# A change to a kernel

A Trainium2 kernel in raw Bass. Each change is traced through the code before it is run; then its result is given, and at the end why.

## The inputs

From the reference program:

~~~python
D_MODEL = 1024
BATCH = 1
SEQ = 1024
DEPTH = 1
DEC_BATCH = 8
DEC_SEQ = 8
PAST_LEN = 256
PAGE_SIZE = 128
BRANCH_W = D_MODEL // 2
GLA_H = 4
GLA_DK = BRANCH_W // (2 * GLA_H)
GLA_DV = BRANCH_W // GLA_H
GLA_LR = 16
GLA_TAU = 16.0
GLA_CHUNK = 64
FOX_HD = 64
FOX_H = BRANCH_W // FOX_HD
FOX_QBLK = 128
CONV_D = BRANCH_W
CONV_W = 3
N_BRANCH = 3
N_EXPERTS = 16
N_GROUPS = 4
EXP_PER_GROUP = N_EXPERTS // N_GROUPS
TOP_K = 2
D_EXPERT = D_MODEL // 4
LN_EPS = 1e-5
DEEPNORM_ALPHA = (2 * DEPTH) ** 0.25
DEEPNORM_BETA = (8 * DEPTH) ** -0.25
IN_SPLITS = (
    ('gla_q', GLA_H * GLA_DK), ('gla_k', GLA_H * GLA_DK), ('gla_v', GLA_H * GLA_DV),
    ('gla_a', GLA_LR), ('gla_r', GLA_H * GLA_DV),
    ('fox_q', FOX_H * FOX_HD), ('fox_k', FOX_H * FOX_HD), ('fox_v', FOX_H * FOX_HD),
    ('fox_f', FOX_H),
    ('conv_b', CONV_D), ('conv_c', CONV_D), ('conv_h', CONV_D),
    ('gate', N_BRANCH * D_MODEL),
)
D_IN = sum(n for _, n in IN_SPLITS)
~~~

The reference program's inputs, by name, type and shape:

~~~text
x_prompt: float32 [1, 1024, 1024]
x_sample: float32 [8, 8, 1024]
cache_fox_k: float32 [1, 20, 128, 8, 64]
cache_fox_v: float32 [1, 20, 128, 8, 64]
cache_fox_logf: float32 [1, 20, 128, 8]
state_gla: float32 [1, 8, 4, 64, 128]
state_conv: float32 [1, 8, 2, 512]
page_table: int32 [8, 2]
w_in: float32 [1, 1024, 7704]
w_gla_a2: float32 [1, 16, 256]
b_gla_a: float32 [1, 256]
gla_norm_g: float32 [1, 512]
b_fox_f: float32 [1, 8]
conv_w: float32 [1, 3, 512]
w_branch: float32 [1, 3, 512, 1024]
w_out: float32 [1, 1024, 1024]
ln1_g: float32 [1, 1024]
ln1_b: float32 [1, 1024]
w_router: float32 [1024, 16]
b_router: float32 [16]
w_e_gate: float32 [1, 16, 1024, 256]
w_e_up: float32 [1, 16, 1024, 256]
w_e_down: float32 [1, 16, 256, 1024]
ln2_g: float32 [1, 1024]
ln2_b: float32 [1, 1024]
~~~

## The kernel

This version passes the check below. Parts that the changes do not touch are left out, as marked.

~~~python
from contextlib import ExitStack
import concourse.bass as bass
import numpy as np
from concourse import mybir
F32 = mybir.dt.float32
F32R = mybir.dt.float32r
I32 = mybir.dt.int32
U32 = mybir.dt.uint32
BF16 = mybir.dt.bfloat16
ALU = mybir.AluOpType
ACT = mybir.ActivationFunctionType
X = mybir.AxisListType.X
D = 1024
KC = D // 128
SEQ = 1024
DB, DT = 8, 8
TOK = SEQ + DB * DT
BW = 512
H_GLA, DK, DV = 4, 64, 128
LR = 16
H_FOX, HD = 8, 64
# ... lines 22 to 24 left out
NE, NG, EPG = 16, 4, 4
# ... lines 26 to 28 left out
NT = 9
# ... lines 30 to 35 left out
    def __init__(self, eng, sem, start=0):
        self.eng, self.sem, self.n = eng, sem, start
# ... lines 38 to 44 left out
    last = [n for n in nums if n + 1 not in nums]
    for a, b in zip(first, last):
        eng.sem_clear(range(a, b + 1))
def clear(nc, sems):
    with nc.Block() as block:
        @block.sync
        def _(eng):
            clear_sems(eng, sems)
def f32(ap):
    return ap.bitcast(F32)
class Shared:
    pass
# ... lines 57 to 69 left out
def stage_front(nc, sh):
    NCH = SEQ // CHUNK
    RW, RH, RO = 2, 4, 4
# ... lines 73 to 95 left out
    def quarters(p, i):
# ... lines 97 to 112 left out
    with ExitStack() as ctx:
        def sb(name, shape, dt=F32):
            return ctx.enter_context(nc.sbuf_tensor("fr_" + name, shape, dt))
        def sem(name):
            return sh.sem("fr_" + name)
# ... lines 118 to 120 left out
        S = sh.slab_raw[:, RW * W1:RW * W1 + 4 * 2 * DV].rearrange("p (b n) -> p b n", b=4)
        wide = sb("wide", [128, 4 * NT * DV + 5 * TOK])
# ... lines 123 to 150 left out
        (const, pool_s, cleared, x_tr, x_head, x_tail, w_head, w_tail, unit_mm, s_out, b2_mm, b2_free,
         c_in, act_s, dve_s, sp_ready, lf_ready, c_ready, lf_out, z_ready, b_ready, e12, e3, e4,
         k_ready, q_ready, att_mm, att_ready, kt_out, ds_mm, s_ready, o_mm, o_out, dss_mm, s0_new, kes_ready,
         sg_ready, ss_ready, root_ready, on_ready, oh_ready, ol_ready, st_ready) = (sem(n) for n in (
             "const", "pool_s", "cleared", "x_tr", "x_head", "x_tail", "w_head", "w_tail", "unit_mm", "s_out",
             "b2_mm", "b2_free", "c_in", "act_s", "dve_s", "sp_ready", "lf_ready", "c_ready",
             "lf_out", "z_ready", "b_ready", "e12", "e3", "e4", "k_ready", "q_ready", "att_mm", "att_ready",
             "kt_out", "ds_mm", "s_ready", "o_mm", "o_out", "dss_mm", "s0_new", "kes_ready", "sg_ready",
             "ss_ready", "root_ready", "on_ready", "oh_ready", "ol_ready", "st_ready"))
        c_st, sm_st, state_in, gla_st, state_st = (sh.dma_sem("fr_" + n) for n in ("c_st", "sm_st", "state_in", "gla_st", "state_st"))
        o_st = [sh.dma_sem(f"fr_o_st{i}") for i in range(RO)]
        x_in, w_in = ([sem(f"{n}{i}") for i in range(m)] for n, m in (("x_in", NT), ("w_in", RW)))
        unit_free = [sem(f"unit_free{i}") for i in range(2)]
# ... lines 164 to 169 stand in the diff
        sh.front.gla_st, sh.front.c_st, sh.front.s0_new, sh.front.o_out = (gla_st, 16 * 8), (c_st, 32), (s0_new, 8), (o_out, 2 * NT)
        def unit_bank(n):
            kind, i, g = units[n]
            if kind == "v":
# ... lines 174 to 181 left out
        def _(eng):
# ... lines 183 to 188 left out
            for m, n in ((mask, 128), (mask_s, 64)):
                f = T[0:n, 0, 0:n]
                ch(eng.memset(f, 1.0))
                ch(eng.affine_select(out=f, in_=f, compare_op=ALU.is_ge, fill=0.0, base=0,
                                     pattern=[[1, n]], channel_multiplier=-1))
                if n == 128:
                    g = f[:, 64:128]
                    ch(eng.affine_select(out=g, in_=g, compare_op=ALU.is_ge, fill=0.0, base=-64,
                                         pattern=[[0, 64]], channel_multiplier=1))
                else:
                    g = f.rearrange("p (b t) -> p b t", b=DB)
                    ch(eng.affine_select(out=g, in_=g, compare_op=ALU.is_ge, fill=0.0, base=0,
                                         pattern=[[-DT, DB], [0, DT]], channel_multiplier=1))
                ch(eng.tensor_copy(m[:, :], f))
            ch(eng.memset(row_b[:, :], 1.0))
            ch(eng.affine_select(out=row_b[:, :], in_=row_b[:, :], compare_op=ALU.is_ge, fill=0.0, base=0,
                                 pattern=[[-DT, DB]], channel_multiplier=1))
            ch(eng.affine_select(out=row_b[:, :], in_=row_b[:, :], compare_op=ALU.is_ge, fill=0.0, base=DT - 1,
                                 pattern=[[DT, DB]], channel_multiplier=-1))
# ... lines 208 to 255 left out
        def _(eng):
            def load_x(t):
                n = 128 if t < 8 else 64
                src = sh.x_prompt[0, 128 * t:128 * t + 128, :] if t < 8 else \
                    sh.x_sample.rearrange("b t d -> (b t) d")
                eng.dma_start(x_tm[0:n, t, :], src).then_inc(x_in[t], 16)
            def load_block(n):
                if n >= RW:
                    eng.wait_ge(w_tail, n - RW + 1)
                eng.dma_start(w_raw[:, n % RW], sh.w_in[0, :, blocks[n]:blocks[n] + 128].rearrange("(k p) n -> p k n", p=128)
                              ).then_inc(w_in[n % RW], 16)
            load_x(0)
            load_x(1)
            eng.wait_ge(cleared, 1)
            for col, at, n in ((FF, 0, H_FOX), (GA, 32, LR)):
                eng.dma_start(w_raw[:, 0, :, at:at + n], sh.w_in[0, :, col:col + n].rearrange("(k p) n -> p k n", p=128)
                              ).then_inc(w_in[0], 16)
            for t in range(2, 5):
                load_x(t)
            load_block(1)
            for t in range(5, NT):
                load_x(t)
            eng.dma_start(bf[:, :], sh.b_fox_f.rearrange("a h -> h a"), allow_slow_non_contiguous=True).then_inc(c_in, 16)
            eng.dma_start(wa2[:, :], sh.w_gla_a2[0]).then_inc(c_in, 16)
            eng.dma_start(bga[:, :], sh.b_gla_a[0].rearrange("(c p) -> p c", p=128), allow_slow_non_contiguous=True).then_inc(c_in, 16)
            eng.dma_start(gnorm[:, :], sh.gla_norm_g[0].rearrange("(c p) -> p c", p=128), allow_slow_non_contiguous=True).then_inc(c_in, 16)
            eng.dma_start(rows[0:16, :], sh.state_conv[0].rearrange("b j c -> (b j) c")).then_inc(c_in, 16)
            eng.dma_start(rows[16:19, :], sh.conv_w[0]).then_inc(c_in, 16)
            for n in range(2, n_block):
                load_block(n)
            for n in (1, 0):
                eng.wait_ge(w_tail, n_block - n)
                load_fox_block(sh, eng, w_raw, n)
# ... lines 289 to 901 left out
def stage_fox(nc, sh):
    RW, RH = 2, 4
# ... lines 904 to 907 left out
        def sb(name, shape, dt=F32):
            return ctx.enter_context(nc.sbuf_tensor("fx_" + name, shape, dt))
        def sem(name):
            return sh.sem("fx_" + name)
# ... lines 912 to 935 left out
        block = sh.block
        sh.fox = Shared()
        sh.fox.pv_done, sh.fox.oT_tr, sh.fox.oT_lo, sh.fox.v_st, sh.fox.k_st = (
            (pv_done, 2 * NQ), (oT_tr, NQ), (oT_lo, NQ), (v_st, 32), (k_st, 32 * 4))
        sh.fox.o_st = [(o_st[i], 32 * (NQ // 2)) for i in range(2)]
# ... lines 941 to 955 left out
        def last(table, Q, h=None):
# ... lines 957 to 1008 left out
        def _(eng):
            eng.dma_start(sh.pages[:, :], sh.page_table.rearrange("b p -> (b p)").unsqueeze(0)).then_inc(pages_in, 16)
            for n in range(RW, NBLK):
                eng.wait_ge(w_tail, n - RW + 1)
                load_fox_block(sh, eng, w_raw, n)
            eng.wait_ge(pages_in, 16)
            eng.wait_ge(w_tail, NBLK)
            eng.wait_ge(p_tr, k_chunk[3, 2] + 1)
            load_gates(sh, eng, 0)
            load_gates(sh, eng, 1)
# ... lines 1019 to 1211 left out
            def exponent(Q, h):
                I, kn = 2 * Q + h, 128 * (Q % 8 + 1)
                eng.wait_ge(s_out, last(out_no, Q, h) + 1)
                eng.activation(P[:, I % 3, 0:kn], P[:, I % 3, 0:kn], ACT.Exp, scale=-1.0,
                               bias=low[:, I % 4, n_chunk(Q) - 1:n_chunk(Q)],
                               accum_out=rsum[:, Q % 4, h:h + 1]).then_inc(exp_done, 1)
# ... lines 1218 to 1384 left out
    eng.scalar_tensor_tensor(out=lo[:, n % 2, :, ks], in0=raw[:, :, ks], scalar=gate_scale(n), in1=f32(hi[:, n % 2, :, ks]),
                             op0=ALU.mult, op1=ALU.subtract).then_inc(sh.g_split, 1)
# ... lines 1387 to 1404 left out
def out_m_heads(sh, eng, t, ks=slice(0, KC)):
    at = slice(128 * t, min(128 * t + 128, TOK))
    eng.activation(sh.xh[:, ks, at], sh.m[:, ks, at], ACT.Copy).then_inc(sh.m_head, 1)
def out_m_tails(sh, eng, t, ks=slice(0, KC), part=1):
    at = slice(128 * t, min(128 * t + 128, TOK))
    eng.wait_ge(sh.m_head, m_count(t, part))
    eng.tensor_tensor(sh.xl[:, ks, at], sh.m[:, ks, at], f32(sh.xh[:, ks, at]), ALU.subtract).then_inc(sh.m_tail, 1)
def stage_gates(nc, sh):
# ... lines 1413 to 1419 left out
    with ExitStack() as ctx:
        def sb(name, shape, dt=F32):
            return ctx.enter_context(nc.sbuf_tensor("gt_" + name, shape, dt))
        def sem(name):
            return sh.sem("gt_" + name)
# ... lines 1425 to 1439 left out
        after, ones, at = late[5][:, 0:128], late[5][:, 128:256], late[5][:, 256:384].rearrange("p (i h) -> p i h", h=H_FOX)
# ... lines 1441 to 1450 left out
        sh.gates = Shared()
        gate_mm, sg_ready = sh.gate_mm, sh.sg_ready
        (o_in, br_mm, mul_done, m_done) = (sem(n) for n in ("o_in", "br_mm", "mul_done", "m_done"))
        sh.gates.br_mm, sh.gates.m_done = (br_mm, 3 * UJ), (m_done, 3 * UJ)
# ... lines 1455 to 1460 left out
        block = sh.block
# ... lines 1462 to 1469 left out
        def _(eng):
            ch = Chain(eng, pool_s)
            ch(eng.memset(after[:, :], 1.0))
            ch(eng.affine_select(out=after[:, :], in_=after[:, :], compare_op=ALU.is_gt, fill=0.0, base=0,
                                 pattern=[[-1, 128]], channel_multiplier=1))
            ch(eng.memset(ones[:, :], 1.0))
            for m, fill, pattern in ((tsel, 1.0, [[0, 2 * DB], [-1, DT]]), (bsel, 1.0, [[-1, DB], [0, 2 * DT]]),
                                     (bmask, 0.0, [[-1, DB], [0, DT]])):
                ch(eng.memset(m[:, :], 0.0 if fill else -BIG))
                view = m[:, :].rearrange("p (a b) -> p a b", a=pattern[0][1])
                ch(eng.affine_select(out=view, in_=view, compare_op=ALU.not_equal, fill=fill, base=0, pattern=pattern,
                                     channel_multiplier=1))
            ch(eng.memset(tmask[:, :], 0.0))
            view = tmask[:, :].rearrange("p (b t) -> p b t", b=DB)
            ch(eng.affine_select(out=view, in_=view, compare_op=ALU.is_ge, fill=-BIG, base=0, pattern=[[0, DB], [-1, DT]],
                                 channel_multiplier=1))
            ch(eng.memset(selh[:, :, :], 0.0))
            for p in range(4):
                view = selh[:, p, :].rearrange("p (b h t) -> p b h t", b=DB, h=2)
                ch(eng.affine_select(out=view, in_=view, compare_op=ALU.not_equal, fill=1.0, base=-2 * p,
                                     pattern=[[0, DB], [-1, 2], [0, DT]], channel_multiplier=1))
            for i in range(NP):
                if i == 4:
                    eng.wait_ge(k_tr, 6)
                if i == 10:
                    eng.wait_ge(k_tr, 11)
                n = page(eng, i)
                eng.dma_start(vp(i), sh.cache_fox_v[0, bass.ds(n, 1)].rearrange("o s h d -> (o s) (h d)")
                              ).then_inc(v_in, 16)
            eng.wait_ge(v_in, 16 * NP)
# ... lines 1500 to 1721 left out
            def exponent(p):
                eng.wait_ge(nm_ready, p + 1)
                if p >= 2:
                    eng.wait_ge(p_tr, p - 1)
                eng.activation(P[:, p % 2, :], sh.ps[:, 5 + p % 2, 0:KN], ACT.Exp, bias=nm[:, p:p + 1],
                               accum_out=rsum[:, p:p + 1]).then_inc(exp_done, 1)
# ... lines 1728 to 1796 left out
        def _(eng):
# ... lines 1798 to 1804 left out
            def add_decay(p):
                if p >= 2:
                    eng.wait_ge(s_mm, p - 1)
                eng.tensor_tensor(ST[:, p % 2], st_bank(p).rearrange("p (i h t) -> p i h t", h=2, t=DT),
                                  at[:, :, 2 * p:2 * p + 2].unsqueeze(3).broadcast_to([128, NP, 2, DT]),
                                  ALU.add).then_inc(st_out, 1)
# ... lines 1811 to 1823 left out
            def multiply(v):
# ... lines 1825 to 1827 left out
                eng.scalar_tensor_tensor(out=sh.m[:, fb, t0:t0 + tn], in0=sh.m[:, fb, t0:t0 + tn], scalar=1.0,
                                         in1=sh.ps[:, branch_bank(v), 0:tn], op0=ALU.add, op1=ALU.mult).then_inc(m_done, 1)
            def accumulate(j, v):
# ... lines 1831 to 1836 left out
                eng.tensor_tensor(sh.m[:, fb, t0:t0 + tn], sh.m[:, fb, t0:t0 + tn], sg[:, v % 4, 0:tn],
                                  ALU.add).then_inc(m_done, 1)
            ch(eng.memset(qbd[:, :, :, :, :], 0.0))
            for h in range(2):
                r = slice(64 * h, 64 * h + 64)
                for p in range(4):
                    last = eng.tensor_copy(qbd[r, p, :, h, :], sh.qs[r, p, :].rearrange("p (b t) -> p b t", b=DB))
                last.then_inc(q_ready, 1)
# ... lines 1845 to 1873 left out
            for h in range(2):
                r = slice(64 * h, 64 * h + 64)
                for p in range(4):
                    last = eng.tensor_tensor(sol[r, p, :].rearrange("p (b t) -> p b t", b=DB), o[r, p, :, h, :],
                                             f32(soh[r, p, :]).rearrange("p (b t) -> p b t", b=DB), ALU.subtract)
                last.then_inc(oT_lo, 1)
# ... lines 1880 to 1885 left out
            for j in (1, 2):
                for s in range(4):
# ... lines 1888 to 1893 left out
                    elif s == 2:
                        eng.wait_ge(sh.pre_head, 1)
                        eng.tensor_tensor(sh.slab_lo[:, 0:SLAB], sh.slab_raw[:, :], f32(sh.slab_hi[:, 0:SLAB]),
                                          ALU.subtract).then_inc(sh.pre_tail, 1)
            for t in range(3):
                out_m_tails(sh, eng, t, slice(3, KC))
def tile_rows(t):
# ... lines 1901 to 1906 stand in the diff
        def sb(name, shape, dt=F32):
            return ctx.enter_context(nc.sbuf_tensor("wo_" + name, shape, dt))
        def sem(name):
            return sh.sem("wo_" + name)
        w_raw = sb("w_raw", [128, KC - TB, D])
# ... lines 1912 to 1919 left out
        wr, brb = sb("wr", [128, KC, NE]), sb("brb", [128, NE])
        stat = sb("stat", [128, 16])
        st, mv = stat[:, 0:12].rearrange("p (a n) -> p a n", a=2), stat[:, 12:14]
        std, rstd = stat[:, 14:15], stat[:, 15:16]
        (c_in, w_head, w_tail, x_in0, x_in1, mix_mm, dve_s, var_ready, std_ready, x1_ready, x1_tr,
         x1T_out, lg_mm, lg_out, r_ready) = (sem(n) for n in (
# ... lines 1926 to 1932 stand in the diff
        @block.sync
        def _(eng):
            def load_x(t):
                if t < 8:
                    eng.dma_start(x[:, t % 2, :], sh.x_prompt[0, 128 * t:128 * t + 128, :]).then_inc(x_in[t % 2], 16)
                else:
                    eng.dma_start(x[0:64, t % 2, :], sh.x_prompt[0, SEQ - 64:SEQ, :]).then_inc(x_in[t % 2], 16)
                    eng.dma_start(x[64:128, t % 2, :], sh.x_sample.rearrange("b t d -> (b t) d")).then_inc(x_in[t % 2], 16)
            def store(t):
                t0, p0 = tile_rows(t)
                for dst in (sh.x1_dram, sh.acc_dram):
                    if t == 0:
                        eng.dma_start(dst[0:128, :], x1[:, 0, :]).then_inc(stored[0], 16)
                    eng.dma_start(dst[128 + t0 + p0:128 + t0 + 128, :], x1[p0:128, t % TB, :]).then_inc(stored[t % TB], 16)
            eng.wait_ge(*sh.gates.br_mm)
            for k in range(TB, KC):
                eng.dma_start(w_raw[:, k - TB, :], sh.w_out[0, 128 * k:128 * k + 128, :]).then_inc(w_in[k - TB], 16)
            eng.wait_ge(*sh.gates.m_done)
            for dst, src in ((gb, sh.ln1_g), (bb, sh.ln1_b)):
                eng.dma_start(dst[:, :], src.broadcast_to([128, D])).then_inc(c_in, 16)
            eng.dma_start(brb[:, :], sh.b_router.unsqueeze(0).broadcast_to([128, NE])).then_inc(c_in, 16)
            eng.dma_start(wr[:, :, :], sh.w_router.rearrange("(k p) n -> p k n", p=128)).then_inc(c_in, 16)
            for t in range(NT):
                if t < 2:
                    eng.wait_ge(w_tail, t + 1)
                else:
                    eng.wait_ge(x1_ready, t - 1)
                load_x(t)
                if t >= 2:
                    store(t - 2)
# ... lines 1963 to 1968 stand in the diff
                eng.wait_ge(x1_ready, t + 1)
                if t >= 1:
                    eng.wait_ge(lg_out, t)
                for half in range(2):
                    for k in range(4):
                        c0 = 128 * (4 * half + k)
                        last = eng.transpose(sh.ps[:, 6 + half, 128 * k:128 * k + 128], x1[:, t % TB, c0:c0 + 128],
                                             sh.ident[:, :])
                    last.then_inc(x1_tr, 1)
            def router(t):
                eng.wait_ge(x1T_out, 2 * t + 2)
                for k in range(KC):
                    last = eng.matmul(sh.ps[:, 6, 0:NE], x1T[:, k, :], wr[:, k, :], start=(k == 0), stop=(k == KC - 1))
                last.then_inc(lg_mm, 1)
            def mix(t, half, ks):
                t0, _p0 = tile_rows(t)
                for k in ks:
                    for i, (m, w) in enumerate(((sh.xh, w_hi), (sh.xl, w_hi), (sh.xh, w_lo))):
                        last = eng.matmul(sh.ps[:, 2 * (t % TB) + half, :], m[:, k, t0:t0 + 128],
                                          w[k][:, 512 * half:512 * half + 512],
                                          start=(k == 0 and i == 0), stop=(k == KC - 1 and i == 2), skip_group_check=True)
                if half == 1 and ks[-1] == KC - 1:
                    last.then_inc(mix_mm, 1)
            every = range(KC)
# ... lines 1993 to 1999 left out
            for k in range(TB, KC - 2):
                eng.wait_ge(w_tail, k - TB + 1)
# ... lines 2002 to 2006 left out
            eng.wait_ge(w_tail, KC - TB)
# ... lines 2008 to 2011 left out
            for t in range(TB, NT):
                eng.wait_ge(sh.m_tail, m_count(t))
                eng.wait_ge(r_ready, t - TB + 1)
# ... lines 2015 to 2033 left out
        def _(eng):
            def x1T_copy(t):
                if t == 0:
                    eng.wait_ge(w_tail, KC - TB)
                for half in range(2):
                    eng.wait_ge(x1_tr, 2 * t + half + 1)
                    if t >= 1 and half == 0:
                        eng.wait_ge(lg_mm, t)
                    eng.activation(x1T[:, 4 * half:4 * half + 4, :],
                                   sh.ps[:, 6 + half, :].rearrange("p (k n) -> p k n", k=4), ACT.Copy).then_inc(x1T_out, 1)
# ... lines 2044 to 2051 stand in the diff
            out_m_heads(sh, eng, 4)
            out_m_heads(sh, eng, 5)
            spread_root(0)
            out_m_heads(sh, eng, 6)
            out_m_heads(sh, eng, 7)
            x1T_copy(0)
            spread_root(1)
            out_m_heads(sh, eng, 8)
            spread_root(2)
            x1T_copy(1)
            spread_root(3)
            x1T_copy(2)
            spread_root(4)
            x1T_copy(3)
# ... lines 2066 to 2076 stand in the diff
            ch = Chain(eng, dve_s)
            def logits(t):
                eng.wait_ge(lg_mm, t + 1)
                eng.tensor_tensor(sh.lg[:, t, :], sh.ps[:, 6, 0:NE], brb[:, :], ALU.add).then_inc(lg_out, 1)
            def residual(t):
                eng.wait_ge(mix_mm, t + 1)
                eng.wait_ge(x_in[t % 2], 16 * (t // 2 + 1) if t < 8 else 16 * 6)
                eng.scalar_tensor_tensor(out=x[:, t % 2, :], in0=x[:, t % 2, :], scalar=ALPHA,
                                         in1=sh.ps[:, 2 * (t % TB):2 * (t % TB) + 2, :].rearrange("p a n -> p (a n)"),
                                         op0=ALU.mult, op1=ALU.add).then_inc(r_ready, 1)
# ... lines 2087 to 2090 left out
                eng.tensor_scalar(mv[:, 1:2], mv[:, 1:2], EPS, None, ALU.add).then_inc(var_ready, 1)
            def normalise(t):
# ... lines 2093 to 2096 left out
                if t >= TB:
                    eng.wait_ge(stored[t % TB], stores_done(t // TB, t % TB))
                    eng.wait_ge(x1_tr, 2 * (t - TB + 1))
                eng.scalar_tensor_tensor(out=x1[:, t % TB, :], in0=x[:, t % 2, :], scalar=rstd, in1=bb[:, :],
                                         op0=ALU.mult, op1=ALU.add).then_inc(x1_ready, 1)
                eng.wait_ge(x1_ready, t + 1)
            for k in range(TB, KC):
                eng.wait_ge(w_head, k - TB + 1)
                eng.tensor_tensor(w_lo[k], w_raw[:, k - TB, :], f32(w_hi[k]), ALU.subtract).then_inc(w_tail, 1)
            out_m_tails(sh, eng, 3)
            out_m_tails(sh, eng, 4)
            eng.wait_ge(c_in, 64)
            for t in range(NT):
# ... lines 2110 to 2124 stand in the diff
RGU, RDN, RX, RY = 3, 2, 4, 2
def routing(nc, sh, ctx, mo):
    def sb(name, shape, dt=F32):
# ... lines 2128 to 2141 stand in the diff
    ohc = ohx[:, 1:NT + 1, :]
    tot, again = sb("tot", [128, NE, NT + 1]), sb("again", [128, NE, NT + 1])
    base = sb("base", [128, NE, NT])
    before_, ones = sb("before", [128, 128]), sb("ones", [128, 128])
    sloti, blk, pos = (sb(n, [128, 2, NT], I32) for n in ("sloti", "blk", "pos"))
    place = sb("place", [128, 128])
    tokf = vals[:, :, 0].rearrange("p (c t) -> p c t", c=2)
    tcmp, tsum = sb("tcmp", [128, NE - 1]), sb("tsum", [128, 2])
    turn = sb("turn", [128, NE - 1])
    at_pos = mo.lo_gu[:, 0].rearrange("p k m n -> p (k m n)")[:, 0:N2 * 128].rearrange("p (s n) -> p s n", n=128)
    what = mo.lo_gu[:, 1].rearrange("p k m n -> p (k m n)")[:, 0:N2 * 3 * NTILE].rearrange("p (s n) -> p s n", s=N2)
# ... lines 2153 to 2160 stand in the diff
            ch = Chain(eng, pool_s)
            ch(eng.iota(desc[:, :], pattern=[[-1, NE]], base=NE, channel_multiplier=0,
                        allow_small_or_imprecise_dtypes=True))
            ch(eng.iota(place[:, :], pattern=[[1, 128]], base=0, channel_multiplier=0,
                        allow_small_or_imprecise_dtypes=True))
            ch(eng.iota(own[:, :], pattern=[[0, 1]], base=0, channel_multiplier=1,
                        allow_small_or_imprecise_dtypes=True))
# ... lines 2168 to 2171 left out
            ch(eng.memset(turn[:, RGU - 1:NE - 1:RGU], 1.0 - RGU))
            ch(eng.memset(ones[:, :], 1.0))
            ch(eng.memset(one16[:, :], 1.0))
            ch(eng.memset(before_[:, :], 1.0))
            ch(eng.affine_select(out=before_[:, :], in_=before_[:, :], compare_op=ALU.is_gt, fill=0.0, base=0,
                                 pattern=[[1, 128]], channel_multiplier=-1))
            ch(eng.iota(tokf[:, :, 0:8], pattern=[[0, 2], [128, 8]], base=128, channel_multiplier=1,
# ... lines 2179 to 2241 stand in the diff
            ch(tt(vals[:, :, 2], flat_wt(wt[:, :, :]), flat_wt(f32(wt_hi[:, :, :])), ALU.subtract))
            eng.wait_ge(r_mm, 1)
            ch(eng.tensor_tensor_scan(tot[:, :, :].rearrange("p e t -> p (e t)"), again[:, :, :].rearrange("p e t -> p (e t)"),
                                      sh.ps[:, 1, 0:(NT + 1) * NE], 0.0, ALU.mult, ALU.add))
            ch(ts(padded[:, :], tot[:, :, NT], 127.0, None, ALU.add))
            ch(ts(whole[:, :], padded[:, :], 7, None, ALU.arith_shift_right))
            ch(eng.tensor_copy(nt[:, :], whole[:, :]))
            ch(eng.tensor_tensor_scan(incl[:, :], one16[:, :], nt[:, :], 0.0, ALU.mult, ALU.add))
            ch(tt(off[:, :], incl[:, :], nt[:, :], ALU.subtract))
            ch(ts(off[:, :], off[:, :], 128.0, None, ALU.mult))
# ... lines 2252 to 2258 stand in the diff
            ch(eng.memset(slot_f[0:64, :, NT - 1:NT], 0.0))
            ch(eng.tensor_copy(sloti[:, :, :], slot_f[:, :, :]))
            ch(ts(pos[:, :, :], sloti[:, :, :], 127, None, ALU.bitwise_and))
            ch(ts(blk[:, :, :], sloti[:, :, :], 7, None, ALU.arith_shift_right))
            ch(eng.memset(blk[0:64, :, NT - 1:NT], NTILE + 1))
# ... lines 2264 to 2276 stand in the diff
            ch(eng.reduce_sum(tsum[:, 1:2], tcmp[:, :], axis=X))
            ch(eng.tensor_copy(mo.eid[:, :], tsum[:, 0:1]))
            ch(eng.tensor_copy(mo.side_gu[:, :], tsum[:, 1:2]))
            ch(ts(mo.side_d[:, :], mo.eid[:, :], 1, None, ALU.bitwise_and))
            eng.tensor_scalar(mo.after[:, :], incl[0:1, :], 1.0, None, ALU.add).then_inc(mo.plan_ready, 1)
            eng.wait_ge(slots_mm, 1)
            ch(tt(found[:, :], sh.ps[:, 7, 0:NTILE], own[:, :].broadcast_to([128, NTILE]), ALU.max))
            eng.tensor_copy(mo.slot_idx[:, :], found[:, :]).then_inc(mo.idx_ready, 1)
            ch(ts(mo.slot_wt[:, :], sh.ps[:, 7, NTILE:2 * NTILE], 1.0 / ALPHA, None, ALU.mult))
# ... lines 2286 to 2288 left out
def stage_experts(nc, sh):
    with ExitStack() as ctx:
        def sb(name, shape, dt=F32):
            return ctx.enter_context(nc.sbuf_tensor("mo_" + name, shape, dt))
        def sem(name):
            return ctx.enter_context(nc.semaphore("mo_" + name))
# ... lines 2295 to 2306 left out
        mo.eid, mo.after = sb("eid", [128, 1], I32), sb("after", [1, NE], I32)
# ... lines 2308 to 2315 left out
        x_in, y_st = [sem(f"x_in{i}") for i in range(RX)], [sem(f"y_st{i}") for i in range(RY)]
# ... lines 2317 to 2325 left out
        route = routing(nc, sh, ctx, mo)
        block = ctx.enter_context(nc.Block())
# ... lines 2328 to 2330 left out
        def _(eng):
# ... lines 2332 to 2365 left out
            for i, (dst, src) in enumerate(((gb, sh.ln2_g), (bb, sh.ln2_b))):
                eng.wait_ge(x_tr, 2 * (NTILE - RX + i + 1))
                eng.dma_start(dst, src.broadcast_to([128, D])).then_inc(c_in, 16)
# ... lines 2369 to 2382 left out
        def _(eng):
            def gather(i):
                if i >= RX:
                    eng.wait_ge(x_tr, 2 * (i - RX + 1))
                eng.indirect_dma_start(out=xg[:, i % RX, :], out_offset=None, in_=sh.x1_dram[:, :],
                                       in_offset=bass.IndirectOffsetOnAxis(ap=mo.slot_idx[:, i:i + 1], axis=0)
                                       ).then_inc(x_in[i % RX], 16)
            def add_rows(i):
                if i >= 1:
                    eng.wait_ge(y_st[(i - 1) % RY], 16 * ((i - 1) // RY + 1))
                eng.wait_ge(y_out, 2 * i + 2)
                eng.indirect_dma_start(out=sh.acc_dram[:, :],
                                       out_offset=bass.IndirectOffsetOnAxis(ap=mo.slot_idx[:, i:i + 1], axis=0),
# ... lines 2396 to 2401 stand in the diff
            for i in range(RX):
                gather(i)
            for i in range(RX, NTILE):
                gather(i)
                if i >= RX + 3:
                    add_rows(i - RX - 3)
            for i in range(NTILE - RX - 3, NTILE):
                add_rows(i)
        @block.tensor
        def _(eng):
            def transpose_x(i):
                eng.wait_ge(x_in[i % RX], 16 * (i // RX + 1))
                if i >= 1:
                    eng.wait_ge(x_tail, i)
                for half in range(2):
                    for k in range(4):
                        c0 = 128 * (4 * half + k)
                        last = eng.transpose(sh.ps[:, half, 128 * k:128 * k + 128], xg[:, i % RX, c0:c0 + 128], sh.ident[:, :])
                    last.then_inc(x_tr, 1)
# ... lines 2421 to 2437 left out
            def in_tails(i):
                r = i % 2
                eng.wait_ge(tail_gu, 2 * i + 4)
                for k in range(KC):
                    last = eng.matmul(sh.ps[:, 2 + r, :], xh[:, r, k, :], lo_gu[:, r, k].rearrange("p m n -> p (m n)"),
                                      start=False, stop=(k == KC - 1))
                last.then_inc(gu_mm, 1)
            def transpose_h(i):
# ... lines 2446 to 2448 left out
                for f in range(2):
                    last = eng.transpose(sh.ps[:, 4, 128 * f:128 * f + 128], h[:, i % 2, 128 * f:128 * f + 128], sh.ident[:, :])
                last.then_inc(h_tr, 1)
            def last_down():
# ... lines 2453 to 2461 left out
                for f in range(2):
                    eng.wait_ge(tail_part, f + 1)
                    for half in range(2):
                        last = eng.matmul(sh.ps[:, 5 + half, :], hh[:, f, :], lo_d[:, f, 512 * half:512 * half + 512],
                                          start=False, stop=(f == 1), skip_group_check=True)
                        if f == 1:
                            last.then_inc(y_mm, 1)
            def down(i):
# ... lines 2470 to 2479 left out
                for half in range(2):
                    for f in range(2):
                        last = eng.matmul(sh.ps[:, 5 + half, :], hh[:, f, :], lo_d[:, f, 512 * half:512 * half + 512],
                                          start=False, stop=(f == 1), skip_group_check=True)
                    last.then_inc(y_mm, 1)
# ... lines 2485 to 2501 left out
        def _(eng):
# ... lines 2503 to 2591 left out
        def _(eng):
# ... lines 2593 to 2630 left out
            def h_tail(i):
                eng.wait_ge(hh_ready, i + 1)
                eng.tensor_tensor(hl[:, :, :], sh.ps[:, 4, 0:256].rearrange("p (f n) -> p f n", f=2), f32(hh[:, :, :]),
                                  ALU.subtract).then_inc(hl_ready, 1)
# ... lines 2635 to 2660 left out
            def normalise(t):
# ... lines 2662 to 2668 left out
                eng.scalar_tensor_tensor(out=total(t), in0=y[:, t % 2, :], scalar=rstd[:, c], in1=bb,
                                         op0=ALU.mult, op1=ALU.add).then_inc(o_ready, 1)
# ... lines 2671 to 2676 left out
def build(nc, ins, outs, upto=99):
    sh = Shared()
    sh.x_prompt = ins["x_prompt"]
    sh.x_sample = ins["x_sample"]
    sh.cache_fox_k = ins["cache_fox_k"]
    sh.cache_fox_v = ins["cache_fox_v"]
    sh.cache_fox_logf = ins["cache_fox_logf"]
    sh.state_gla = ins["state_gla"]
    sh.state_conv = ins["state_conv"]
    sh.page_table = ins["page_table"]
    sh.w_in = ins["w_in"]
    sh.w_gla_a2 = ins["w_gla_a2"]
    sh.b_gla_a = ins["b_gla_a"]
    sh.gla_norm_g = ins["gla_norm_g"]
    sh.b_fox_f = ins["b_fox_f"]
    sh.conv_w = ins["conv_w"]
    sh.w_branch = ins["w_branch"]
    sh.w_out = ins["w_out"]
    sh.ln1_g = ins["ln1_g"]
    sh.ln1_b = ins["ln1_b"]
    sh.w_router = ins["w_router"]
    sh.b_router = ins["b_router"]
    sh.w_e_gate = ins["w_e_gate"]
    sh.w_e_up = ins["w_e_up"]
    sh.w_e_down = ins["w_e_down"]
    sh.ln2_g = ins["ln2_g"]
    sh.ln2_b = ins["ln2_b"]
    sh.y_prompt = outs["y_prompt"]
    sh.y_sample = outs["y_sample"]
    sh.prompt_fox_k = outs["prompt_fox_k"]
    sh.prompt_fox_v = outs["prompt_fox_v"]
    sh.prompt_fox_logf = outs["prompt_fox_logf"]
    sh.prompt_gla = outs["prompt_gla"]
    sh.prompt_conv = outs["prompt_conv"]
    sh.sample_fox_k = outs["sample_fox_k"]
    sh.sample_fox_v = outs["sample_fox_v"]
    sh.sample_fox_logf = outs["sample_fox_logf"]
    sh.sample_gla = outs["sample_gla"]
    sh.sample_conv = outs["sample_conv"]
    sh.oT_hi = nc.dram_tensor("oT_hi", [3, BW, TOK], F32, kind="Internal").ap()
    sh.oT_lo = nc.dram_tensor("oT_lo", [3, BW, TOK], F32, kind="Internal").ap()
    sh.x1_dram = nc.dram_tensor("x1_dram", [128 + TOK, D], F32, kind="Internal").ap()
    sh.acc_dram = nc.dram_tensor("acc_dram", [128 + TOK, D], F32, kind="Internal").ap()
    sh.c_dram = nc.dram_tensor("c_dram", [4, H_FOX, TOK], F32, kind="Internal").ap()
    with ExitStack() as ctx:
        def sb(name, shape, dt=F32):
            return ctx.enter_context(nc.sbuf_tensor(name, shape, dt))
        sems, used = ctx.enter_context(ExitStack()), []
        def sem(name):
            used.append(sems.enter_context(nc.semaphore(name)))
            return used[-1]
        sh.sem = sem
        sh.dma_sem = lambda name: ctx.enter_context(nc.semaphore(name))
        sh.ps = ctx.enter_context(nc.psum_tensor("ps", [128, 8, 512], F32))
        sh.ident = sb("ident", [128, 128])
        sh.fox_w_in = [sem("fox_w_in0"), sem("fox_w_in1")]
        sh.fox_head, sh.fox_tail = sem("fox_head"), sem("fox_tail")
        sh.gate_mm, sh.sg_ready = sem("gate_mm"), sem("sg_ready")
        sh.half_head, sh.half_tail = sem("half_head"), sem("half_tail")
        sh.g_loaded, sh.g_head, sh.g_split = sem("g_loaded"), sem("g_head"), sem("g_split")
# ... lines 2737 to 2742 stand in the diff
            sh.slab_raw = dense.enter_context(nc.sbuf_tensor("slab_raw", [128, SLAB], F32))
            sh.slab_hi = dense.enter_context(nc.sbuf_tensor("slab_hi", [128, 2 * SLAB], F32R))
            sh.slab_lo = dense.enter_context(nc.sbuf_tensor("slab_lo", [128, 2 * SLAB], F32R))
            stage_front(nc, sh)
            sh.heads = dense.enter_context(nc.sbuf_tensor("heads", [128, D], F32))
# ... lines 2748 to 2753 stand in the diff
            if upto < 1:
                return
            dense.enter_context(nc.sbuf_tensor("m_space", [128, KC, TOK], F32))
            stage_gates(nc, sh)
# ... lines 2758 to 2782 left out
    for name, shape in _OUTS:
# ... lines 2784 to 2787 left out
~~~

## The check

Each version is built for the chip and then run in the instruction-level simulator with its race detector on. The run must end, and the outputs must be finite and agree with the reference within bounds. A version can fail by a data race, a semaphore race, a deadlock, NaN or inf, wrong values, a read of memory that it has not written, or a refusal by the build. The simulator fills memory that was never written with NaN and refuses most reads of bytes that still belong to an earlier tile.

## Change 1, to the kernel above

~~~diff
--- before.py
+++ after.py
@@ -164,6 +164,7 @@
         block = sh.block
         POOL_DONE = 8 + 3 + 3 + 5
         sh.front = Shared()
+        sh.front.x_in = x_in
         sh.front.units, sh.front.chunks, sh.front.bank2 = (unit_mm, len(units)), (ol_ready, len(chunk)), (b2_free, len(bank2))
         sh.front.unit_free = [(unit_free[i], len(range(i, len(units), 2))) for i in range(2)]
         sh.front.o_st = [(o_st[r], 32 * (len(chunk) // RO)) for r in range(RO)]
@@ -1901,6 +1902,46 @@
     return (128 * t, 0) if t < 8 else (TOK - 128, 64)
 def stores_done(n, i):
     return 32 * n + (32 if i == 0 else 0)
+def choice_space(nc, ctx, prefix):
+    c = Shared()
+    c.e, c.pm = (ctx.enter_context(nc.sbuf_tensor(prefix + n, [128, NT, NE], F32)) for n in ("e", "pm"))
+    c.s6 = ctx.enter_context(nc.sbuf_tensor(prefix + "s6", [128, NT * NG, 6], F32))
+    c.gs, c.geq, c.gsel = (ctx.enter_context(nc.sbuf_tensor(prefix + n, [128, NT, NG], F32)) for n in ("gs", "geq", "gsel"))
+    c.a, c.b = (ctx.enter_context(nc.sbuf_tensor(prefix + n, [128, NT], F32)) for n in ("a", "b"))
+    return c
+def wide(ap, n):
+    return ap.unsqueeze(2).broadcast_to([128, ap.shape[1], n])
+def exponents_in(sh, eng, ch, c, ts, sem):
+    ch(eng.reduce_max(c.a[:, ts], sh.lg[:, ts, :], axis=X))
+    eng.tensor_tensor(c.e[:, ts, :], sh.lg[:, ts, :], wide(c.a[:, ts], NE), ALU.subtract).then_inc(sem, 1)
+def first_max(sh, eng, ch, c, ts, value, best, out, k):
+    n = ts.stop - ts.start
+    desc = c.desc[:, NE - k:].unsqueeze(1).broadcast_to([128, n, k])
+    ch(eng.reduce_max(best, value, axis=X))
+    if n == 1:
+        ch(eng.scalar_tensor_tensor(out=out, in0=value, scalar=best, in1=desc, op0=ALU.is_equal, op1=ALU.mult))
+    else:
+        ch(eng.tensor_tensor(out, value, wide(best, k), ALU.is_equal))
+        ch(eng.tensor_tensor(out, out, desc, ALU.mult))
+    ch(eng.reduce_max(c.b[:, ts], out, axis=X))
+    ch(eng.tensor_tensor(out, out, wide(c.b[:, ts], k), ALU.is_equal))
+def pick_two(sh, eng, ch, c, ts):
+    n = (ts.stop - ts.start) * NG
+    e, pm, gsel = c.e[:, ts, :], c.pm[:, ts, :], c.gsel[:, ts, :]
+    groups = lambda ap: ap.rearrange("p t (g n) -> p (t g) n", g=NG)
+    each = lambda ap: ap.rearrange("p t g -> p (t g)").unsqueeze(2).broadcast_to([128, n, EPG])
+    at = 0
+    for d in (1, 2, 3):
+        ch(eng.tensor_tensor(c.s6[:, 0:n, at:at + 4 - d], groups(e)[:, :, 0:4 - d], groups(e)[:, :, d:4], ALU.add))
+        at += 4 - d
+    ch(eng.reduce_max(c.gs[:, ts, :].rearrange("p t g -> p (t g)"), c.s6[:, 0:n, :], axis=X))
+    first_max(sh, eng, ch, c, ts, c.gs[:, ts, :], c.a[:, ts], gsel, NG)
+    ch(eng.tensor_scalar(c.geq[:, ts, :], gsel, -1.0, None, ALU.add))
+    ch(eng.tensor_tensor(groups(pm), groups(e), each(gsel), ALU.mult))
+    ch(eng.tensor_tensor(groups(pm), groups(pm), each(c.geq[:, ts, :]), ALU.add))
+    first_max(sh, eng, ch, c, ts, pm, sh.v1[:, ts], sh.oh1[:, ts, :], NE)
+    ch(eng.scalar_tensor_tensor(out=pm, in0=sh.oh1[:, ts, :], scalar=-4.0, in1=pm, op0=ALU.mult, op1=ALU.add))
+    first_max(sh, eng, ch, c, ts, pm, sh.v2[:, ts], sh.oh2[:, ts, :], NE)
 def stage_out(nc, sh):
     TB = 3
     with ExitStack() as ctx:
@@ -1926,7 +1967,9 @@
              "c_in", "w_head", "w_tail", "x_in0", "x_in1", "mix_mm", "dve", "var_ready",
              "std_ready", "x1_ready", "x1_tr", "x1T_out", "lg_mm", "lg_out", "r_ready"))
         x_in = [x_in0, x_in1]
-        w_in = [sem(f"w_in{k}") for k in range(TB, KC)]
+        w_in = sh.front.x_in[0:KC - TB]
+        desc_ready, exp_in, exp_out = (sem(n) for n in ("desc_ready", "exp_in", "exp_out"))
+        sh.early.desc = sb("desc", [128, NE])
         stored = [sh.dma_sem(f"wo_stored{i}") for i in range(TB)]
         sh.rows_stored = [(stored[i], stores_done(NT // TB, i)) for i in range(TB)]
         block = sh.block
@@ -1963,6 +2006,10 @@
             for t in range(NT - 2, NT):
                 eng.wait_ge(x1_ready, t + 1)
                 store(t)
+        @block.gpsimd
+        def _(eng):
+            eng.iota(sh.early.desc[:, :], pattern=[[-1, NE]], base=NE, channel_multiplier=0,
+                     allow_small_or_imprecise_dtypes=True).then_inc(desc_ready, 1)
         @block.tensor
         def _(eng):
             def transpose_x1(t):
@@ -2044,8 +2091,11 @@
             def spread_root(t):
                 eng.wait_ge(var_ready, t + 1)
                 eng.activation(std, mv[:, 1:2], ACT.Sqrt).then_inc(std_ready, 1)
+            def exponent(i, ts):
+                eng.wait_ge(exp_in, i + 1)
+                eng.activation(sh.early.e[:, ts, :], sh.early.e[:, ts, :], ACT.Exp).then_inc(exp_out, 1)
             for k in range(TB, KC):
-                eng.wait_ge(w_in[k - TB], 16)
+                eng.wait_ge(w_in[k - TB], 16 + 16)
                 eng.activation(w_hi[k], w_raw[:, k - TB, :], ACT.Copy).then_inc(w_head, 1)
             eng.wait_ge(*sh.gates.m_done)
             out_m_heads(sh, eng, 3)
@@ -2066,11 +2116,14 @@
             spread_root(5)
             x1T_copy(4)
             spread_root(6)
+            exponent(0, slice(0, 5))
             x1T_copy(5)
             x1T_copy(6)
             spread_root(7)
+            exponent(1, slice(5, 7))
             x1T_copy(7)
             spread_root(8)
+            exponent(2, slice(7, 8))
             x1T_copy(8)
         @block.vector
         def _(eng):
@@ -2110,15 +2163,28 @@
                 if 3 <= t < 8:
                     logits(t - TB)
                 if t == 7:
+                    eng.wait_ge(desc_ready, 1)
+                    eng.wait_ge(lg_out, 5)
+                    exponents_in(sh, eng, ch, sh.early, slice(0, 5), exp_in)
+                    eng.wait_ge(exp_out, 1)
+                    pick_two(sh, eng, ch, sh.early, slice(0, 5))
                     logits(5)
                 if t == 8:
                     logits(6)
+                    eng.wait_ge(lg_out, 7)
+                    exponents_in(sh, eng, ch, sh.early, slice(5, 7), exp_in)
+                    eng.wait_ge(exp_out, 2)
+                    pick_two(sh, eng, ch, sh.early, slice(5, 6))
                 residual(t)
                 if t == 8:
                     logits(7)
                 normalise(t)
                 if t + 5 < NT:
                     out_m_tails(sh, eng, t + 5)
+            eng.wait_ge(lg_out, 8)
+            exponents_in(sh, eng, ch, sh.early, slice(7, 8), exp_in)
+            eng.wait_ge(exp_out, 3)
+            pick_two(sh, eng, ch, sh.early, slice(6, 8))
             logits(8)
 NTILE = (2 * TOK - NE) // 128 + NE
 WC = 2048
@@ -2128,14 +2194,14 @@
         return ctx.enter_context(nc.sbuf_tensor("rt_" + name, shape, dt))
     def sem(name):
         return ctx.enter_context(nc.semaphore("rt_" + name))
-    N4, N2 = NT * NG, 2 * NT
-    e, p, pm, oh1, oh2, slot, rank = (sb(n, [128, NT, NE]) for n in (
-        "e", "p", "pm", "oh1", "oh2", "slot", "rank"))
-    s6, gs, geq, gsel = sb("s6", [128, N4, 6]), sb("gs", [128, NT, NG]), sb("geq", [128, NT, NG]), sb("gsel", [128, NT, NG])
-    a, b, v1, v2 = (sb(n, [128, NT]) for n in ("a", "b", "v1", "v2"))
+    N2 = 2 * NT
+    c8 = choice_space(nc, ctx, "rt_")
+    slot, rank = sb("slot", [128, NT, NE]), sb("rank", [128, NT, NE])
+    a, oh1, oh2, v1, v2 = c8.a, sh.oh1, sh.oh2, sh.v1, sh.v2
+    last = slice(NT - 1, NT)
     wt, slot_f = sb("wt", [128, 2, NT]), sb("slot_f", [128, 2, NT])
     vals, wt_hi = sb("vals", [128, N2, 3]), sb("wt_hi", [128, 2, NT], F32R)
-    desc = sb("desc", [128, NE])
+    desc = c8.desc = sb("desc", [128, NE])
     nt, incl, off, one16 = (sb(n, [128, NE]) for n in ("nt", "incl", "off", "one16"))
     padded, whole = sb("padded", [128, NE], I32), sb("whole", [128, NE], I32)
     ohx = sb("ohx", [128, NT + 1, NE])
@@ -2153,8 +2219,9 @@
     late = mo.y[:, :, :].rearrange("p a n -> p (a n)")
     in_blk = late[:, 0:N2 * NTILE].rearrange("p (s n) -> p s n", s=N2)
     found, own = sb("found", [128, NTILE], I32), sb("own", [128, 1])
-    (pool_s, dve_s, act_s, exp_in, oh_ready, r_mm, slots_ready, slots_mm) = (sem(n) for n in (
-        "pool", "dve", "act", "exp_in", "oh_ready", "r_mm", "slots_ready", "slots_mm"))
+    (pool_s, dve_s, act_s, exp_in, oh_ready, r_mm, blocks_ready, what_ready, pos_ready, slots_mm) = (sem(n) for n in (
+        "pool", "dve", "act", "exp_in", "oh_ready", "r_mm", "blocks_ready", "what_ready", "pos_ready", "slots_mm"))
+    quarters = [slice(0, 5), slice(5, NT), slice(NT, NT + 5), slice(NT + 5, 2 * NT)]
     POOL_DONE = 14
     class Parts:
         def constants(eng):
@@ -2179,63 +2246,47 @@
                         allow_small_or_imprecise_dtypes=True))
             ch(eng.iota(tokf[:, :, 8:9], pattern=[[0, 2], [0, 1]], base=TOK, channel_multiplier=1,
                         allow_small_or_imprecise_dtypes=True))
+        def slot_values(eng):
+            for half in range(2):
+                at = slice(NT * half, NT * half + NT)
+                eng.wait_ge(blocks_ready, half + 1)
+                for c in range(3):
+                    eng.tensor_tensor(what[:, at, NTILE * c:NTILE * c + NTILE], in_blk[:, at, :],
+                                      vals[:, at, c].unsqueeze(2).broadcast_to([128, NT, NTILE]),
+                                      ALU.mult).then_inc(what_ready, 1)
         def exponent(eng):
             eng.wait_ge(exp_in, 1)
-            eng.activation(e[:, :, :], e[:, :, :], ACT.Exp).then_inc(act_s, 1)
+            eng.activation(c8.e[:, last, :], c8.e[:, last, :], ACT.Exp).then_inc(act_s, 1)
         def count(eng):
             eng.wait_ge(pool_s, POOL_DONE)
             eng.wait_ge(oh_ready, 1)
             eng.matmul(sh.ps[:, 1, 0:(NT + 1) * NE], ones[:, :], ohx[:, :, :].rearrange("p t e -> p e t"), start=True,
                        stop=True).then_inc(r_mm, 1)
-            eng.matmul(sh.ps[:, 0, 0:NT * NE], before_[:, :], ohc.rearrange("p t e -> p e t"), start=True,
+            eng.matmul(sh.ps[:, 2, 0:NT * NE], before_[:, :], ohc.rearrange("p t e -> p e t"), start=True,
                        stop=True).then_inc(r_mm, 1)
         def fill_slots(eng):
             for s in range(N2):
-                if s % NT == 0:
-                    eng.wait_ge(slots_ready, s // NT + 1)
+                for i, q in enumerate(quarters):
+                    if s == q.start:
+                        eng.wait_ge(what_ready, 3 * (i // 2 + 1))
+                        eng.wait_ge(pos_ready, i + 1)
                 last = eng.matmul(sh.ps[:, 7, 0:3 * NTILE], at_pos[:, s, :], what[:, s, :],
                                   start=(s == 0), stop=(s == N2 - 1))
             last.then_inc(slots_mm, 1)
         def choose(eng):
             ch = Chain(eng, dve_s)
             tt, ts = eng.tensor_tensor, eng.tensor_scalar
-            def wide(ap, n=NE):
-                return ap.unsqueeze(2).broadcast_to([128, ap.shape[1], n])
-            def first_max(value, best, out, k):
-                ch(eng.reduce_max(best, value, axis=X))
-                ch(tt(out, value, wide(best, k), ALU.is_equal))
-                ch(tt(out, out, desc[:, NE - k:].unsqueeze(1).broadcast_to([128, NT, k]), ALU.mult))
-                ch(eng.reduce_max(b[:, :], out, axis=X))
-                ch(tt(out, out, wide(b[:, :], k), ALU.is_equal))
-            ch(eng.reduce_max(a[:, :], sh.lg[:, :, :], axis=X))
-            tt(e[:, :, :], sh.lg[:, :, :], wide(a[:, :]), ALU.subtract).then_inc(exp_in, 1)
+            exponents_in(sh, eng, ch, c8, last, exp_in)
             eng.wait_ge(act_s, 1)
-            ch(eng.reduce_sum(a[:, :], e[:, :, :], axis=X))
-            ch(eng.reciprocal(a[:, :], a[:, :]))
-            ch(tt(p[:, :, :], e[:, :, :], wide(a[:, :]), ALU.mult))
-            pg = p[:, :, :].rearrange("p t (g n) -> p (t g) n", g=NG)
-            at = 0
-            for d in (1, 2, 3):
-                ch(tt(s6[:, :, at:at + 4 - d], pg[:, :, 0:4 - d], pg[:, :, d:4], ALU.add))
-                at += 4 - d
-            ch(eng.reduce_max(gs[:, :, :].rearrange("p t g -> p (t g)"), s6[:, :, :], axis=X))
             eng.wait_ge(pool_s, POOL_DONE)
-            first_max(gs[:, :, :], a[:, :], gsel[:, :, :], NG)
-            ch(ts(geq[:, :, :], gsel[:, :, :], -1.0, None, ALU.add))
-            g4 = lambda ap: ap.rearrange("p t g -> p (t g)").unsqueeze(2).broadcast_to([128, N4, EPG])
-            pmg = pm[:, :, :].rearrange("p t (g n) -> p (t g) n", g=NG)
-            ch(tt(pmg, pg, g4(gsel[:, :, :]), ALU.mult))
-            ch(tt(pmg, pmg, g4(geq[:, :, :]), ALU.add))
-            first_max(pm[:, :, :], v1[:, :], oh1[:, :, :], NE)
-            ch(eng.scalar_tensor_tensor(out=pm[:, :, :], in0=oh1[:, :, :], scalar=-4.0, in1=pm[:, :, :],
-                                        op0=ALU.mult, op1=ALU.add))
-            first_max(pm[:, :, :], v2[:, :], oh2[:, :, :], NE)
+            pick_two(sh, eng, ch, c8, last)
             ch(tt(ohc, oh1[:, :, :], oh2[:, :, :], ALU.add))
             eng.memset(ohx[0:64, NT, :], 0.0).then_inc(oh_ready, 1)
-            ch(tt(a[:, :], v1[:, :], v2[:, :], ALU.add))
+            ch(eng.tensor_copy(c8.b[:, :], v2[:, :]))
+            ch(tt(a[:, :], v1[:, :], c8.b[:, :], ALU.add))
             ch(eng.reciprocal(a[:, :], a[:, :]))
             ch(tt(wt[:, 0, :], v1[:, :], a[:, :], ALU.mult))
-            ch(tt(wt[:, 1, :], v2[:, :], a[:, :], ALU.mult))
+            ch(tt(wt[:, 1, :], c8.b[:, :], a[:, :], ALU.mult))
             ch(eng.tensor_copy(wt_hi[:, :, :], wt[:, :, :]))
             flat_wt = lambda ap: ap.rearrange("p c t -> p (c t)")
             ch(eng.tensor_copy(vals[:, :, 1], flat_wt(f32(wt_hi[:, :, :]))))
@@ -2252,7 +2303,7 @@
             eng.wait_ge(r_mm, 2)
             ch(tt(base[:, :, :], tot[:, :, 0:NT], off[:, :].unsqueeze(2).broadcast_to([128, NE, NT]), ALU.add))
             ch(tt(rank[:, :, :], base[:, :, :].rearrange("p e t -> p t e"),
-                  sh.ps[:, 0, 0:NT * NE].rearrange("p (e t) -> p t e", e=NE), ALU.add))
+                  sh.ps[:, 2, 0:NT * NE].rearrange("p (e t) -> p t e", e=NE), ALU.add))
             for c, oh in enumerate((oh1, oh2)):
                 ch(tt(slot[:, :, :], rank[:, :, :], oh[:, :, :], ALU.mult))
                 ch(eng.reduce_sum(slot_f[:, c, :], slot[:, :, :], axis=X))
@@ -2264,13 +2315,13 @@
             every = [128, NT, NTILE]
             for half in range(2):
                 at = slice(NT * half, NT * half + NT)
-                ch(tt(in_blk[:, at, :], blk[:, half, :].unsqueeze(2).broadcast_to(every),
-                      place[:, 0:NTILE].unsqueeze(1).broadcast_to(every), ALU.is_equal))
-                for c in range(3):
-                    ch(tt(what[:, at, NTILE * c:NTILE * c + NTILE], in_blk[:, at, :],
-                          vals[:, at, c].unsqueeze(2).broadcast_to(every), ALU.mult))
-                tt(at_pos[:, at, :], pos[:, half, :].unsqueeze(2).broadcast_to([128, NT, 128]),
-                   place[:, :].unsqueeze(1).broadcast_to([128, NT, 128]), ALU.is_equal).then_inc(slots_ready, 1)
+                tt(in_blk[:, at, :], blk[:, half, :].unsqueeze(2).broadcast_to(every),
+                   place[:, 0:NTILE].unsqueeze(1).broadcast_to(every), ALU.is_equal).then_inc(blocks_ready, 1)
+            flat_pos = pos[:, :, :].rearrange("p c t -> p (c t)")
+            for at in quarters:
+                n = at.stop - at.start
+                tt(at_pos[:, at, :], flat_pos[:, at].unsqueeze(2).broadcast_to([128, n, 128]),
+                   place[:, :].unsqueeze(1).broadcast_to([128, n, 128]), ALU.is_equal).then_inc(pos_ready, 1)
             ch(ts(tcmp[:, :], incl[:, 0:NE - 1], own[:, :], None, ALU.is_le))
             ch(eng.reduce_sum(tsum[:, 0:1], tcmp[:, :], axis=X))
             ch(tt(tcmp[:, :], tcmp[:, :], turn[:, :], ALU.mult))
@@ -2396,6 +2447,7 @@
                                        in_=y[:, i % RY, :], in_offset=None, compute_op=ALU.add).then_inc(y_st[i % RY], 16)
             eng.memset(small[:, :], EPS / ALPHA ** 2).then_inc(small_set, 1)
             route.constants(eng)
+            route.slot_values(eng)
             for stored in sh.rows_stored:
                 eng.wait_ge(*stored)
             eng.wait_ge(mo.idx_ready, 1)
@@ -2737,6 +2789,8 @@
         sh.pre_in, sh.pre_head, sh.pre_tail = sem("pre_in"), sem("pre_head"), sem("pre_tail")
         sh.m_head, sh.m_tail = sem("m_head"), sem("m_tail")
         sh.lg = sb("lg", [128, NT, NE])
+        sh.oh1, sh.oh2 = sh.ps[:, 0, 0:NT * NE].rearrange("p (t e) -> p t e", e=NE), sh.lg
+        sh.v1, sh.v2 = (sh.ps[:, 0, NT * (NE + i):NT * (NE + i) + NT] for i in range(2))
         with ExitStack() as dense, nc.Block() as sh.block:
             sh.xh = dense.enter_context(nc.sbuf_tensor("xh", [128, KC, TOK], F32R))
             sh.xl = dense.enter_context(nc.sbuf_tensor("xl", [128, KC, TOK], F32R))
@@ -2748,6 +2802,8 @@
             sh.qs, sh.kTs = (sh.heads[:, 256 * i:256 * i + 256].rearrange("p (c n) -> p c n", c=4) for i in range(2))
             sh.vs = sh.heads[0:DB * DT, 512:1024]
             sh.pages = dense.enter_context(nc.sbuf_tensor("pages", [1, DB * NPAGE], I32))
+            with ExitStack() as over:
+                sh.early = choice_space(nc, over, "ch_")
             with ExitStack() as over:
                 sh.m = over.enter_context(nc.sbuf_tensor("m", [128, KC, TOK], F32))
             stage_fox(nc, sh)
~~~

### Trace

1. The diff, in order.
- `sh.front.x_in = x_in` exports the nine x-load semaphores.
- New helpers: `choice_space`, `wide`, `exponents_in`, `first_max`, `pick_two`.
- `stage_out`: `w_in` becomes `x_in[0:5]`. New are `desc_ready`, `exp_in`, `exp_out`, a 64-byte `desc`, a gpsimd `iota`, three ACT exponents and three vector `pick_two` groups.
- `routing`: only tile 8 is chosen there, and `before_` counts move from bank 0 to bank 2. `what` moves to gpsimd under `blocks_ready`/`what_ready`, and `at_pos` is built in four parts under `pos_ready`.
- `build`: `oh1`, `v1`, `v2` live in PSUM bank 0, `oh2` is `sh.lg`, and `sh.early` lies under the start of `sh.m`.

2. Can the reused `w_in` semaphores be met by the wrong increments? `load_x(t)` in the front adds 16 to each of `x_in[0..4]`. `stage_out` adds 16 more on the same semaphores for k = 3..7, and the wait is `16 + 16`. The second DMA is issued only after `eng.wait_ge(*sh.gates.br_mm)`, long after the front consumed its x tiles. Thirty-two requires both complete transfers, so nothing partial passes.

3. Is bank 0 free when `oh1` is first written? `mix(t)` writes banks `2*(t%3)+half`: t=6 uses 0 and 1, t=7 uses 2 and 3, t=8 uses 4 and 5. The first `pick_two` is in iteration t=7 of the vector loop. `residual(6)` waited for `mix_mm` 7 and read banks 0 and 1, and `normalise(6)` ends with a wait on `x1_ready`. Transposes and router use 6 and 7. No later matmul of the stage targets bank 0, so this closes.

4. Does anything overwrite bank 0 before routing has read it? `count` writes bank 1 and now bank 2, and `fill_slots` writes bank 7. `transpose_x(0)` writes bank 0, but it waits on a gather that follows `mo.idx_ready`, which the vector engine raises after its last reads of `oh1` and `v1`. Moving the second count matmul out of bank 0 was needed and is done. Bank 2 was last read by `residual(7)`. The extents fit: `oh1` is 0:144, `v1` 144:153, `v2` 153:162, all within 512.

5. The Trainium skill's PSUM page warns that a VectorE instruction given two PSUM tensor inputs reads the second as zeros. Is there such an instruction?
- `first_max`, n=5 or 2: `tensor_tensor(out, value, wide(best))` has `value` in SBUF and `best` in PSUM: one. `out*desc` and `out == c.b`: one each.
- n=1: `best` is a `[128,1]` pointer scalar, which does not count, and `value` is in SBUF.
- The `-4.0` step takes `oh1` from PSUM and `pm` from SBUF.
- `oh1 + oh2` has `oh2` in SBUF. `v1 + v2` would be two, but `tensor_copy(c8.b, v2)` precedes it and `c8.b` is used.
- `rank` adds SBUF `base` to bank 2.
All outputs into PSUM are fp32. Legal.

6. Is `lg` overwritten as `oh2` before it is consumed? Exponent groups are 0:5, 5:7, 7:8 and tile 8. Picks are 0:5, 5:6, 6:8 and tile 8. Each pick covers tiles whose `exponents_in` finished first: tile 5 and 6 in group two, tile 7 in group three. `logits(8)` writes only row 8. Closed.

7. `c.e` and `m` share bytes. The tensors of the early space sum to 576+576+864+3*144+2*36 = 2520 bytes and lie at the start of `m[:, 0]`. Tails 3 and 4 run before the vector loop, and tails 5 to 8 at t=0..3. Each tail waits `m_head`, so the ACT reads are complete too. `m` writes ended before `m_done`. The first write of `c.a` is at t=7. `m_space` keeps later allocations off these bytes. Closed for every printed user.

8. Does the new ACT/vector handshake deadlock?
- Vector t=7: `logits(4)` needs `x1T_copy(4)`, issued before `exponent(0)`. Vector raises `exp_in` 1 and waits `exp_out` 1. ACT reaches it after `spread_root(6)`, whose `var_ready` 7 came in iteration 6. `logits(5)` then needs `x1T_copy(5)`, just after it.
- ACT `x1T_copy(6)` needs the transpose of tile 6, which waits `lg_out` 6, given by `logits(5)` before `residual(7)`. `spread_root(7)` follows.
- Vector t=8: `logits(6)`, `exp_in` 2; ACT `exponent(1)` comes after `spread_root(7)`. `logits(7)` and `spread_root(8)` follow `x1T_copy(7)`.
- After the loop: `exp_in` 3, `exponent(2)`, then `x1T_copy(8)` and `logits(8)`.
No cycle is visible. The PE interleaving at lines 2015 onward is left out.

9. Values. Unnormalised exponentials have a maximum of 1, and dividing all by one positive sum does not alter group or expert order beyond rounding. Non-selected groups get -1. The chosen expert drops to at most -3, below -1. The weights `v/(v1+v2)` cancel the missing normaliser. For n=1 the fused compare and multiply by `desc` gives the same first-index choice. `c8` holds only tile 8, and `a` and `c8.b` are wholly written before full-width reads. Rows 0 to 7 of `v1`, `oh1` and the rest come from `sh.early`. All nine tiles are covered: 5+1+2+1.

10. `desc` in `stage_out`: the `iota` has no wait before it. Could its bytes still belong to `stage_gates`? Vector's own reading is closed by `wait_ge(desc_ready, 1)`. The write follows only the gpsimd part of the gates stage, while `wr` and `brb`, allocated nearby, are loaded after `m_done`. If a gates buffer reached this high address, this would be an unordered write. The gates allocations are left out, so the overlap cannot be established. It remains open.

11. Routing on gpsimd. `vals[:, :, 0]` comes from chained iotas, and columns 1 and 2 from chained vector operations before `blocks_ready`. `in_blk` half h is signalled by `blocks_ready` h+1. Three products per half raise `what_ready` to 3, then 6, and operands are SBUF only. `fill_slots` waits at s=0: 3 and 1; s=5: 3 and 2; s=9: 6 and 3; s=14: 6 and 4. `pos` is chained before all four parts. Each core reads its own partitions, so the Q7 warning does not bite. `slots_mm` orders later reuse of `what`. The gpsimd waits only on vector work that does not need gpsimd beyond `POOL_DONE`, so there is no cycle. `exponents_in` does not read `desc`, and `pick_two` comes after the `POOL_DONE` wait.

12. Space and names. Routing sheds `p`, `oh1`, `oh2`, `v1` and `v2`, and `stage_out` gains 64 bytes. Semaphores in `stage_out` fall by two net. `last` inside `fill_slots` is assigned there before use, and `choose` reads the outer slice.

13. Weighing. PSUM placement, two-input legality, `lg` reuse, the `m` overlay and the handshake all close on printed lines. The riskiest new access that closes is `oh1` in bank 0, closed by `residual(6)` before the t=7 pick and by the count moving to bank 2. The unwaited `iota` into `desc` is the one open hazard, and would be a data race if it overlaps. No printed line shows the overlap, so a pass is forecast with moderate confidence.

Verdict before the run: it passes the check (chance of passing: 60 in 100).

### Result

The version passed the check. It also gave the right result on a Trainium2 chip.

## Why change 1 passed

A near version failed with a data race:

~~~text
RaceCondition: Single-core race (core 0)
READ(lg) without proper synchronization with prior op WRITE(lg) which is DVE instruction #944, but this READ is only synchronized with DVE instructions through #943.
Prior Instruction I-13387 : DVE TensorTensor wait:S[wo_lg_mm]>=5 out=[dt.float32@lg_set+64:[[144, 128], [1, 16]]] in=[dt.float32@ps_set+3072:[[4096, 128], [1, 16]], dt.float32@wo_brb_set:[[16, 128], [1, 16]]] op=AluOpType.add  update:S[wo_lg_out]++1
Current Instruction I-13389 : DVE TensorReduce wait:S[wo_desc_ready]>=1 out=[dt.float32@ch_a_set:[[9, 128], [1, 5]]] in=[dt.float32@lg_set:[[144, 128], [16, 5], [1, 16]]] op=AluOpType.max axis=AxisListType.X  update:S[wo_dve]++1
~~~

From that version to this one:

~~~diff
--- before.py
+++ after.py
@@ -2165,4 +2165,5 @@
                 if t == 7:
                     eng.wait_ge(desc_ready, 1)
+                    eng.wait_ge(lg_out, 5)
                     exponents_in(sh, eng, ch, sh.early, slice(0, 5), exp_in)
                     eng.wait_ge(exp_out, 1)
@@ -2171,4 +2172,5 @@
                 if t == 8:
                     logits(6)
+                    eng.wait_ge(lg_out, 7)
                     exponents_in(sh, eng, ch, sh.early, slice(5, 7), exp_in)
                     eng.wait_ge(exp_out, 2)
@@ -2180,4 +2182,5 @@
                 if t + 5 < NT:
                     out_m_tails(sh, eng, t + 5)
+            eng.wait_ge(lg_out, 8)
             exponents_in(sh, eng, ch, sh.early, slice(7, 8), exp_in)
             eng.wait_ge(exp_out, 3)
~~~

The easiest place to break is the first choice group. At `t == 7`, `logits(4)` writes row 4 of `sh.lg` on the vector engine. The next vector compute instruction is the `reduce_max` in `exponents_in`, which reads rows 0 to 4.

The near version had only `eng.wait_ge(desc_ready, 1)` between them, and that orders the gpsimd `iota`, not the vector write. The message names the pair. I-13387 writes 16 values at `lg_set+64`, which is 16 × 4. I-13389 reads `[16, 5], [1, 16]` of `lg_set` and is synchronized only through #943, while the write is #944.

The passing version adds `eng.wait_ge(lg_out, 5)`. `logits(0)` to `logits(4)` each increment `lg_out` once, so 5 means that row 4 has landed. `eng.wait_ge(lg_out, 7)` does the same after `logits(6)`, whose row the second group reads next.

The deciding rule is in the Trainium skill's VectorE page and matches the message: issue order on the vector engine does not make a same-engine read after write safe. The reader needs a wait or an explicit drain. `eng.wait_ge(lg_out, 8)` stands after `logits(7)`, but `normalise(8)` with its own `x1_ready` wait already lies between. That this third wait is redundant is likely, not run.

The trace in hindsight. The forecast was right. The pass rested on steps 3 to 9, but the access that mattered was never tested. Step 6 closed `lg` on picks following `exponents_in`, which covers overwriting `lg` as `oh2`, and not the read of a row that `logits(4)` has just written. Step 8 traced the handshake and left out the `lg_out` waits on the vector engine, so the real risk stayed unexamined. 

Step 10 rested on left-out gates allocations and left the unwaited `iota` into `desc` open; the simulator's race detector reported nothing there. The vector/ACT handshake of step 8, whose PE part is left out, also ran to the end.

To carry over. When a change makes the vector engine read a buffer right after its own write to it, find the wait or explicit drain that covers that write and check that a wait's count includes the last row read; a wait on another engine's semaphore does not serve if nothing makes that engine wait for the write, as with `desc_ready` here.
